# A change to a kernel

A Trainium2 kernel in Tile. Each change is traced through the code before it is run; then its result is given, and at the end why.

## The inputs

From the reference program:

~~~python
D_MODEL = 2048
BATCH = 1
SEQ = 256
DEPTH = 2
N_A_LAYERS = max(DEPTH // 2, 1)
N_B_LAYERS = DEPTH - N_A_LAYERS
SSM_EXPAND = 2
D_INNER = SSM_EXPAND * D_MODEL
SSM_HEAD_DIM = 64
SSM_HEADS = D_INNER // SSM_HEAD_DIM
SSM_GROUPS = 8
D_STATE = 128
D_CONV = 4
CHUNK = 128
GN = SSM_GROUPS * D_STATE
CONV_DIM = D_INNER + 2 * GN
D_IN_PROJ = D_INNER + CONV_DIM + SSM_HEADS
ATT_HEAD_DIM = 64
ATT_HEADS = D_MODEL // ATT_HEAD_DIM
KV_HEADS = 4
Q_PER_KV = ATT_HEADS // KV_HEADS
Q_WIDTH = ATT_HEADS * ATT_HEAD_DIM
KV_WIDTH = KV_HEADS * ATT_HEAD_DIM
WINDOW = 128
ROT_DIM = ATT_HEAD_DIM // 4
ROPE_THETA = 500000.0
ALPHA = (2.0 * DEPTH) ** 0.25
BETA = (8.0 * DEPTH) ** -0.25
EPS = 1e-5
kernel_name = "yoco_mamba2_swa_sink_hybrid"
~~~

The reference program's inputs, by name, type and shape:

~~~text
x: float32 [1, 256, 2048]
positions: int32 [1, 256]
ln_g: float32 [2, 2048]
ln_b: float32 [2, 2048]
a_w_in: float32 [1, 2048, 10304]
a_conv_w: float32 [1, 4, 6144]
a_conv_b: float32 [1, 6144]
a_dt_bias: float32 [1, 64]
a_log: float32 [1, 64]
a_d: float32 [1, 64]
a_norm_w: float32 [1, 4096]
a_w_out: float32 [1, 4096, 2048]
kv_w: float32 [2048, 512]
kv_b: float32 [512]
b_w_in: float32 [1, 2048, 4096]
b_q_bias: float32 [1, 2048]
b_sinks: float32 [1, 32]
b_w_out: float32 [1, 2048, 2048]
~~~

## The kernel

This version passes the check below.

~~~python
import math
from contextlib import ExitStack
import concourse.bass as bass
import concourse.tile as tile
from concourse import mybir
from concourse._compat import with_exitstack
F32 = mybir.dt.float32
F32R = mybir.dt.float32r
I32 = mybir.dt.int32
U32 = mybir.dt.uint32
AF = mybir.ActivationFunctionType
ALU = mybir.AluOpType
AX = mybir.AxisListType
P = 128
S = 256
D = 2048
KT = D // P
NG = 8
DI = 4096
KT2 = DI // P
NHD = 64
EPS = 1e-5
NR, NH, NL = 5, 4, 4
AHEAD = 2
TD, TS, CB0 = 3, 5, 8
FIRST = [(0, 1), (1, 2), (2, 4), (4, 6), (6, 8), "h0", (8, 11), (11, 14), (14, 16), "h1"]
ORDER = [(0, 0, 1), (1, 0, 2), (0, 1, 4), (1, 2, 6), (0, 4, 8), (1, 6, 8), (2, 0, 8), (0, 8, 16), (1, 8, 16), (2, 8, 16)]
FW = 256 + 128 + 64
XK_AT = [13, 14, 15, 17]
ZPRI = 200
PRE = 1
CPRI = 0
OUT_AT = [[], [6, 7, 8, 9]] + [[4, 6, 8, 9]] * 5 + [[7]]
BLOCKS = list(range(10))
BLOCKS0 = [6, 7, 8, 9, 0, 1, 2, 3, 4, 5]
CB_AT, TR_AT, Y_AT, NSM = 4, 7, 9, 7
B_ORDER = [("q", 0), ("g", 0), ("q", 1), ("g", 1), ("o", 0), ("q", 2), ("g", 2), ("o", 1),
           ("q", 3), ("g", 3), ("o", 2), ("o", 3)]
RES_AT = [1, 2, 3, 4, 9, 10, 11, 12]
ALPHA = (2.0 * 2) ** 0.25
NEG = -1.0e30
TWO_PI = 2.0 * math.pi
CW1 = 6.28125
CW2 = 0.00193500518798828125
CW3 = TWO_PI - CW1 - CW2
ROUND = 12582912.0
QUANT = 1536.0
PC_CONV = 0
PC_D = PC_CONV + 48 * 5
PC_NW = PC_D + 32
PC_DTB = PC_NW + 32
PC_ALOG = PC_DTB + 1
PC_END = PC_ALOG + 1
@with_exitstack
def trunk(ctx: ExitStack, tc: tile.TileContext, A: dict, out: bass.AP, dbg=None):
    nc = tc.nc
    PSUM = bass.MemoryType.PSUM
    def pool(name, bufs=1, side=None, space=None, stack=ctx):
        kw = {"space": space} if space is not None else {}
        return stack.enter_context(
            tc.tile_pool(name=name, bufs=bufs, side=side, reuse_waits="tile", **kw)
        )
    cst = pool("cst")
    wp = pool("wp")
    mm_ps = pool("mm_ps", space=PSUM)
    ax_ps = pool("ax_ps", space=PSUM)
    dram = pool("dram", space=bass.MemoryType.DRAM)
    uid = [0]
    def nm(s):
        uid[0] += 1
        return f"{s}_{uid[0]}"
    def mm_tile():
        return mm_ps.tile([P, 512], F32, tag="mm", name=nm("mm"), bufs=4)
    def ax_tile():
        return ax_ps.tile([P, 512], F32, tag="ax", name=nm("ax"), bufs=4)
    cc = cst.tile([P, 896], F32, tag="cc", name="cc")
    ident = cc[:, 0:128]
    ones = cc[:, 128:256]
    mask_ssd = cc[:, 256:640]
    tri, anti = cc[:, 256:384], cc[:, 640:768]
    mask_a0 = cc[:, 768:896]
    pc = cst.tile([P, PC_END], F32, tag="pc", name="pc")
    eps_t = cst.tile([P, 1], F32, tag="eps", name="eps_t")
    nc.gpsimd.memset(eps_t[:], EPS)
    class Unit:
        __slots__ = ("h", "l", "parts")
        def tile(self, part, k):
            for a, k0, k1 in self.parts[part]:
                if k0 <= k < k1:
                    return a[:, (k - k0) * P : (k - k0 + 1) * P]
    WHOLE = [(0, 0, KT)]
    BROKEN = [[(0, 0, 1), (144, 1, KT)], [(1968, 0, 1), (16, 1, KT)]]
    def new_unit(places):
        u = Unit()
        u.parts = []
        for tag, n, pl in (("wh", NH, places[0]), ("wl", NL, places[1])):
            t = wp.tile([P, 2112], F32R, tag=tag, name=nm(tag), bufs=n)
            u.parts.append([(t[:, o : o + (k1 - k0) * P], k0, k1) for o, k0, k1 in pl])
        u.h, u.l = u.parts[0][0][0], u.parts[1][0][0]
        return u
    def load_half(u, src, c):
        raw = wp.tile([P, 1024], F32, tag="wr", name=nm("wr"), bufs=NR)
        nc.sync.dma_start(raw[:], src[:, c * 1024 : (c + 1) * 1024])
        return raw
    def split_half(u, raw, c, pin=False):
        for (h, k0, k1), (l, _, _) in zip(*u.parts):
            a, b = max(k0, 8 * c), min(k1, 8 * c + 8)
            if a < b:
                sl = slice((a - k0) * P, (b - k0) * P)
                v = raw[:, (a - 8 * c) * P : (b - 8 * c) * P]
                nc.scalar.activation(h[:, sl], v, AF.Copy)
                m = nc.vector.tensor_tensor(l[:, sl], v, h[:, sl].bitcast(F32), ALU.subtract)
                if pin:
                    tc.keep_in_program_order(m)
    def load_unit(src, places, pin=False):
        u = new_unit(places)
        raws = [load_half(u, src, c) for c in range(2)]
        for c in range(2):
            split_half(u, raws[c], c, pin)
        return u
    def load_first():
        us = [new_unit([WHOLE, WHOLE]) for _ in range(2)]
        raws = {}
        for piece in FIRST:
            if isinstance(piece, str):
                c = int(piece[1])
                split_half(us[1], load_half(us[1], A["wa"][1], c), c)
                continue
            k0, k1 = piece
            n = k1 - k0
            if k0 == 14:
                raw = ap.tile([P, 4 * S], F32, tag="rb", name=nm("first"), bufs=2)
            elif n < 3:
                raw = wp.tile([P, 1024], F32, tag="wr", name=nm("first"), bufs=NR)
            else:
                raw = ap.tile([P, 1536], F32, tag="e", name=nm("first"), bufs=2)
            raw = raw[:, : n * FW].rearrange("p (k c) -> p k c", c=FW)
            nc.sync.dma_start(raw, A["first"][:, k0:k1, :])
            h, l = [p[:, k0 * P : k1 * P].rearrange("p (k c) -> p k c", c=P) for p in (us[0].h, us[0].l)]
            for dh, dl, v in ((xH(k0, k1), xL(k0, k1), raw[:, :, :S]), (h, l, raw[:, :, S : S + P])):
                nc.scalar.activation(dh, v, AF.Copy)
                nc.vector.tensor_tensor(dl, v, dh.bitcast(F32), ALU.subtract)
            for k in range(k0, k1):
                raws[k] = raw[:, k - k0, :]
        return us, raws
    srcs = []
    def wo_srcs(name, j):
        return [A[name][j * 4 + i] for i in range(4)]
    for g in range(NG):
        for b in range(10):
            srcs.append(A["wa"][g * 10 + b])
            if g > 0 and b in OUT_AT[g]:
                srcs.append(A["wo"][(g - 1) * 4 + OUT_AT[g].index(b)])
        if g > 0:
            srcs += [A["wo"][(g - 1) * 4 + i] for i in range(len(OUT_AT[g]), 4)]
    srcs += wo_srcs("wo", NG - 1) + [A["wkv"][i] for i in range(4)]
    broken = set()
    for what, j in B_ORDER:
        if what == "g":
            broken.update(range(len(srcs), len(srcs) + 4))
        srcs += wo_srcs({"q": "wq", "g": "wg", "o": "wb"}[what], j)
    units = []
    used = [0]
    def load_next(n, pin=False):
        for _ in range(n):
            if len(units) == 4:
                nc.sync.dma_start(cc[:], A["cc"])
            if len(units) in XK_AT:
                i = XK_AT.index(len(units))
                v = xr[:, i % 2, i // 2 * 1024 : i // 2 * 1024 + 1024]
                tc.keep_in_program_order(
                    nc.sync.dma_start(v, A["xk"][:, i % 2, i // 2 * 1024 : i // 2 * 1024 + 1024])
                )
            units.append(load_unit(srcs[len(units)], BROKEN if len(units) in broken else [WHOLE, WHOLE], pin))
    def next_unit():
        load_next(min(used[0] + 1 + AHEAD, len(srcs)) - len(units))
        used[0] += 1
        return units[used[0] - 1]
    def mac(ps, ah, al, bh, bl, first, last, pin=False):
        for a, b, i in ((ah, bh, 0), (ah, bl, 1), (al, bh, 2)):
            m = nc.tensor.matmul(ps, a, b, start=first and i == 0, stop=last and i == 2)
            if pin:
                tc.keep_in_program_order(m)
    pending = []
    def later(n, fn):
        pending.append([n, fn])
    def tick():
        ready = []
        for it in list(pending):
            it[0] -= 1
            if it[0] <= 0:
                pending.remove(it)
                ready.append(it[1])
        for fn in ready:
            fn()
    def drain():
        while pending:
            tick()
    xp = pool("xp", side="right")
    xr = xp.tile([P, 2 * D + 120], F32, tag="xr", name="xr")[:, : 2 * D].rearrange("p (h d) -> p h d", h=2)
    a_stack = ExitStack()
    yp = pool("yp", stack=a_stack)
    w_stack = ExitStack()
    ap = pool("ap", stack=w_stack)
    class Split:
        def __init__(self, name, first, at0, at1):
            gap = (at1 - at0) % 256 // 4
            t = ap.tile([P, KT * S + 64], F32R, tag=name, name=name)
            a = at0 // 4
            b = a + first * S + gap
            self.first = first
            self.parts = [
                t[:, a : a + first * S].rearrange("p (k s) -> p k s", s=S),
                t[:, b : b + (KT - first) * S].rearrange("p (k s) -> p k s", s=S),
            ]
        def __call__(self, k0, k1):
            i = int(k0 >= self.first)
            assert i or k1 <= self.first
            o = self.first * i
            return self.parts[i][:, k0 - o : k1 - o, :]
    xH = Split("xH", 1, 0, 192)
    xL = Split("xL", 1, 64, 192)
    def pinned(m, pin):
        if pin:
            tc.keep_in_program_order(m)
    def out_unit(aH, aL, h, u, nb, first, rms=None, pin=False, c0=0, c1=512):
        ps = mm_tile()[:, : c1 - c0]
        hs = slice(h * P, (h + 1) * P)
        for k in range(4):
            ks = slice(k * 512 + c0, k * 512 + c1)
            pinned(nc.tensor.matmul(ps, aH[:, k, hs], u.h[:, ks], start=k == 0, stop=False), pin)
            pinned(nc.tensor.matmul(ps, aL[:, k, hs], u.h[:, ks], start=False, stop=False), pin)
            pinned(nc.tensor.matmul(ps, aH[:, k, hs], u.l[:, ks], start=False, stop=k == 3), pin)
        v = xr[:, h, nb * 512 + c0 : nb * 512 + c1]
        if first:
            nc.vector.scalar_tensor_tensor(v, v, ALPHA, ps, ALU.mult, ALU.add)
        elif rms is not None:
            nc.vector.scalar_tensor_tensor(v, ps, rms[:, h : h + 1], v, ALU.mult, ALU.add)
        else:
            nc.vector.tensor_tensor(v, v, ps, ALU.add)
    def out_last(aH, aL, stats, done):
        us = []
        for nb in range(4):
            us.append(next_unit())
            out_unit(aH, aL, 0, us[nb], nb, False)
            stats(0, nb)
            if nb == 0:
                out_unit(aH, aL, 1, us[nb], nb, False)
                stats(1, nb)
        done(0)
        for nb in range(1, 4):
            n = 256 if nb == 3 else 512
            for c0 in range(0, 512, n):
                out_unit(aH, aL, 1, us[nb], nb, False, None, False, c0, c0 + n)
                stats(1, nb, c0, c0 + n)
        done(1)
    def narrow(ps, u, k0, k1, pin=False):
        for k in range(k0, k1):
            ks = slice(k * P, (k + 1) * P)
            mac(
                ps[:, :S], u.h[:, ks], u.l[:, ks], xH(k, k + 1)[:, 0, :], xL(k, k + 1)[:, 0, :],
                k == 0, k == KT - 1, pin,
            )
    def first_products():
        us, raws = load_first()
        units.extend(us)
        nc.sync.dma_start(pc[:], A["pc"])
        pss = [mm_tile() for _ in range(3)]
        for i, k0, k1 in ORDER:
            if i:
                narrow(pss[i], us[i - 1], k0, k1, True)
                continue
            for k in range(k0, k1):
                for h in range(2):
                    tc.keep_in_program_order(
                        nc.tensor.matmul(
                            pss[0][64 * h : 64 * h + 64, :P], raws[k][:, S + P :], raws[k][:, h * P : (h + 1) * P],
                            start=k == 0, stop=k == KT - 1,
                        )
                    )
        return pss
    dtx = ap.tile([P, 2, NHD], F32, tag="dtx", name="dtx")
    rtk = ap.tile([P, 2, 2 * NHD], F32, tag="rtk", name="rtk")
    rscr = dram.tile([P, S], F32, tag="rscr", name="rscr")
    def make_dt(ps):
        f = [ap.tile([P, S], F32, tag="sm", name=nm("f"), bufs=NSM) for _ in range(5)]
        u, e, rec, z, w, q, dt, da = [x[:, i * P : (i + 1) * P] for x in f[:4] for i in range(2)]
        bias = pc[:, PC_DTB : PC_DTB + 1]
        aneg = ap.tile([P, 1], F32, tag="aneg", name="aneg")
        def first():
            nc.vector.tensor_scalar(u, ps[:, :P], bias, None, ALU.add)
            nc.scalar.activation(e, ps[:, :P], AF.Abs, bias=bias)
            nc.scalar.activation(e, e, AF.Exp, scale=-1.0)
            nc.scalar.activation(aneg[:], pc[:, PC_ALOG : PC_ALOG + 1], AF.Exp)
            nc.vector.tensor_scalar(aneg[:], aneg[:], -1.0, None, ALU.mult)
            nc.vector.tensor_scalar(rec, e, 0.5, 1.0, ALU.mult, ALU.add)
            nc.vector.reciprocal(rec, rec)
            nc.vector.tensor_tensor(z, e, rec, ALU.mult)
            nc.vector.scalar_tensor_tensor(w, z, 0.25, z, ALU.mult, ALU.mult)
            nc.vector.tensor_scalar(q, w, 1.0 / 15.0, None, ALU.mult)
        def second():
            ops = nc.vector
            for d in (13.0, 11.0, 9.0, 7.0, 5.0, 3.0):
                tc.keep_in_program_order(ops.scalar_tensor_tensor(q, q, 1.0 / d, w, ALU.add, ALU.mult))
            tc.keep_in_program_order(ops.scalar_tensor_tensor(q, q, 1.0, z, ALU.add, ALU.mult))
            tc.keep_in_program_order(ops.scalar_tensor_tensor(dt, u, 0.0, q, ALU.max, ALU.add))
            return third
        def third():
            ops = nc.vector
            sums = f[4][:].rearrange("p (k t) -> p k t", k=2)
            hi, lo, one = rec, q, u
            nc.gpsimd.memset(one, 1.0)
            tc.keep_in_program_order(ops.tensor_scalar(da, dt, aneg[:], None, ALU.mult))
            tc.keep_in_program_order(ops.tensor_scalar(hi, da, QUANT, None, ALU.add))
            tc.keep_in_program_order(ops.tensor_scalar(hi, hi, QUANT, None, ALU.subtract))
            tc.keep_in_program_order(ops.tensor_tensor(lo, da, hi, ALU.subtract))
            for k, v in enumerate((hi, lo)):
                tc.keep_in_program_order(
                    ops.tensor_tensor_scan(sums[:, k, :], one, v, 0.0, ALU.mult, ALU.add)
                )
            tot = ap.tile([P, 2], F32, tag="tot", name="tot")
            nc.scalar.copy(tot[64:128, :], sums[0:64, :, P - 1])
            for k in range(2):
                nc.vector.tensor_scalar(
                    sums[64:128, k, :], sums[64:128, k, :], tot[64:128, k : k + 1], None, ALU.add
                )
            nc.scalar.activation(z, sums[:, 1, :], AF.Exp)
            for h in range(2):
                r, t = slice(64 * h, 64 * h + 64), slice(h * P, (h + 1) * P)
                nc.scalar.dma_start(rscr[0:64, t], sums[r, 0, :])
                nc.scalar.dma_start(rscr[64:128, t], z[r])
            return sums, dt, f[3]
        return first, second
    def turn_dt(sums, dt, q):
        pt = ax_tile()
        for i, v in enumerate((sums[:, 0, :], sums[:, 1, :], dt)):
            nc.tensor.transpose(pt[:, i * P : (i + 1) * P], v, ident)
        nc.scalar.copy(
            rtk[:].rearrange("p c (k h) -> p k c h", k=2),
            pt[:, :256].rearrange("p (k c h) -> p k c h", k=2, c=2),
        )
        elo = q[:]
        nc.scalar.activation(
            elo[:, :128].rearrange("p (c h) -> p c h", c=2), rtk[:, :, 64:128], AF.Exp, scale=-1.0
        )
        nc.vector.tensor_tensor(
            dtx[:], pt[:, 256:384].rearrange("p (c h) -> p c h", c=2),
            elo[:, :128].rearrange("p (c h) -> p c h", c=2), ALU.mult,
        )
    def conv_silu(ps, t, dst):
        def w(i):
            c = PC_CONV + t * 5 + i
            return pc[:, c : c + 1]
        a = ap.tile([P, S], F32, tag="cv", name=nm("cv"), bufs=3)
        with tc.high_priority(CPRI):
            nc.scalar.activation(a[:], ps[:, :S], AF.Identity, scale=w(3), bias=w(4))
            for sft in (1, 2, 3):
                nc.vector.scalar_tensor_tensor(
                    a[:, sft:], ps[:, : S - sft], w(3 - sft), a[:, sft:], ALU.mult, ALU.add
                )
        nc.scalar.activation(dst, a[:], AF.Tanh)
        nc.vector.scalar_tensor_tensor(dst, dst, 1.0, a[:], ALU.add, ALU.mult)
    rbs = {}
    es = {}
    els = {}
    def scale_x(i):
        v = xr[:, i % 2, i // 2 * 1024 : i // 2 * 1024 + 1024]
        tc.keep_in_program_order(nc.scalar.activation(v, v, AF.Copy, scale=ALPHA))
    def load_decay(g, hf):
        rb = ap.tile([P, 4, S], F32, tag="rb", name=nm("rb"), bufs=2)
        h0 = g * 8 + hf * 4
        sp = g > 1 or (g, hf) == (0, 1)
        m = (nc.sync if sp else nc.gpsimd).dma_start(
            rb[:],
            rscr[h0 : h0 + 4, :]
            .rearrange("h q -> (h q)").partition_broadcast(P)
            .rearrange("p (h q) -> p h q", h=4),
        )
        if sp and g < 2:
            tc.keep_in_program_order(m)
        rbs[g, hf] = rb
    def load_low(g):
        el = ap.tile([P, 4, S], F32, tag="el", name=nm("el"), bufs=1)
        rows = rscr[64 + g * 8 : 64 + g * 8 + 8, :].rearrange("(i r) q -> r i q", r=2)
        for r in range(2):
            m = (nc.gpsimd if g == 1 else nc.sync).dma_start(
                el[64 * r : 64 * r + 64, :, :], rows[r].partition_broadcast(64)
            )
            if g == 0:
                tc.keep_in_program_order(m)
        els[g] = el
    def sum_decay(g, hf):
        rb = rbs[g, hf]
        h0 = g * 8 + hf * 4
        e = ap.tile([P, 4, 384], F32, tag="e", name=nm("e"), bufs=2)
        for h in range(4):
            for c, cols in ((0, slice(0, 256)), (1, slice(256, 384))):
                m = nc.scalar.activation(
                    e[:, h, cols], rb[:, h, c * P :], AF.Relu, scale=-1.0, bias=rtk[:, c, h0 + h : h0 + h + 1]
                )
                if g < 2:
                    tc.keep_in_program_order(m)
        es[g, hf] = e
    def exp_decay(g, hf):
        e = es[g, hf]
        nc.scalar.activation(e[:], e[:], AF.Exp, scale=-1.0)
    class G:
        pass
    gs = [G() for _ in range(NG)]
    def in_b(g, ps):
        gs[g].bt = ap.tile([P, S], F32, tag="bt", name=nm("bt"), bufs=1)
        conv_silu(ps, g * 6, gs[g].bt[:])
    def in_c(g, ps):
        gs[g].ct = ap.tile([P, S], F32, tag="ct", name=nm("ct"), bufs=1)
        conv_silu(ps, g * 6 + 1, gs[g].ct[:])
    def in_xs(g, i, ps):
        xs = ap.tile([P, S], F32, tag="sm", name=nm("xs"), bufs=NSM)
        conv_silu(ps, g * 6 + 2 + i, xs[:])
        gs[g].__dict__.setdefault("xs", {})[i] = xs
    def in_z(g, i, ps):
        z = ap.tile([P, S], F32, tag="zz", name=nm("z"), bufs=4)
        with tc.high_priority(ZPRI):
            nc.scalar.activation(z[:], ps[:, :S], AF.Tanh, scale=0.5)
            nc.vector.scalar_tensor_tensor(z[:], z[:], 1.0, ps[:, :S], ALU.add, ALU.mult)
        gs[g].__dict__.setdefault("z", {})[i] = z
    def cb(g):
        st = gs[g]
        cbm = ap.tile([P, 384], F32, tag="cbm", name=nm("cbm"), bufs=1)
        ps = ax_tile()
        nc.tensor.matmul(ps[:, :256], st.bt[:, :128], st.ct[:], start=True, stop=True)
        nc.tensor.matmul(ps[:, 256:384], st.bt[:, 128:], st.ct[:, 128:], start=True, stop=True)
        nc.vector.tensor_tensor(cbm[:], ps[:, :384], mask_ssd, ALU.mult)
        st.cbm = cbm
    def by_cb(g, hf):
        e = es[g, hf]
        nc.vector.tensor_tensor(e[:], e[:], gs[g].cbm[:].unsqueeze(1).to_broadcast([P, 4, 384]), ALU.mult)
    def tr(g):
        st = gs[g]
        st.xd = {}
        for k in range(2):
            ps = ax_tile()
            for i in (2 * k, 2 * k + 1):
                for c in range(2):
                    o = (i % 2) * S + c * P
                    nc.tensor.transpose(ps[:, o : o + P], st.xs[i][:, c * P : (c + 1) * P], ident)
            for i in (2 * k, 2 * k + 1):
                o = (i % 2) * S
                xd = ap.tile([P, 2, 2, 64], F32, tag="xd", name=nm("xd"), bufs=4)
                hh = g * 8 + 2 * i
                nc.vector.tensor_tensor(
                    xd[:], ps[:, o : o + S].rearrange("p (c h d) -> p c h d", c=2, h=2),
                    dtx[:, :, hh : hh + 2].unsqueeze(3).to_broadcast([P, 2, 2, 64]), ALU.mult,
                )
                st.xd[i] = xd
    def ymm(g):
        st = gs[g]
        st.yz = ap.tile([P, 4, S], F32, tag="yz", name=nm("yz"), bufs=1)
        for k in range(2):
            ps = ax_tile()
            for i in (2 * k, 2 * k + 1):
                o = (i % 2) * S
                xd = st.xd[i]
                for c in range(2):
                    cols = slice(o + c * P, o + S)
                    for r in range(2):
                        e = es[g, i // 2][:, 2 * (i % 2) + r, :]
                        nc.tensor.matmul(
                            ps[64 * r : 64 * r + 64, cols], xd[:, c, r, :], e[:, 256:] if c else e[:, :256],
                            start=c == 0, stop=c == 1,
                        )
            two = slice(2 * k, 2 * k + 2)
            nc.vector.tensor_tensor(
                st.yz[:, two, :], ps[:].rearrange("p (i q) -> p i q", i=2), els[g][:, two, :], ALU.mult
            )
            for i in (2 * k, 2 * k + 1):
                col = PC_D + g * 4 + i
                v = st.yz[:, i, :]
                nc.vector.scalar_tensor_tensor(v, st.xs[i][:], pc[:, col : col + 1], v, ALU.mult, ALU.add)
    def gate(g, i):
        st = gs[g]
        v = st.yz[:, i, :]
        nc.gpsimd.tensor_tensor(v, v, st.z[i][:], ALU.mult)
        q = ap.tile([P, S], F32, tag="sm", name=nm("sq"), bufs=NSM)
        nc.gpsimd.tensor_tensor(q[:], v, v, ALU.mult)
        if i == 0:
            st.ss = q
        else:
            nc.gpsimd.tensor_tensor(st.ss[:], st.ss[:], q[:], ALU.add)
        if i == 0:
            st.y = (
                yp.tile([P, 4, S], F32R, tag="yH", name=nm("yH"), bufs=2),
                yp.tile([P, 4, S], F32R, tag="yL", name=nm("yL"), bufs=2),
            )
        yH, yL = st.y
        c = PC_NW + g * 4 + i
        nc.scalar.activation(yH[:, i, :], v, AF.Copy, scale=pc[:, c : c + 1])
        nc.vector.scalar_tensor_tensor(
            yL[:, i, :], v, pc[:, c : c + 1], yH[:, i, :].bitcast(F32), ALU.mult, ALU.subtract
        )
    def norm(g):
        st = gs[g]
        ps = ax_tile()
        for h in range(2):
            nc.tensor.matmul(
                ps[:, h : h + 1], st.ss[:, h * P : (h + 1) * P], ones[:, 0:1], start=True, stop=True
            )
        r = yp.tile([P, 32], F32, tag="rms", name=nm("r"), bufs=2)[:, :2]
        nc.scalar.activation(r, ps[:, :2], AF.Ln, scale=1.0 / 2048.0, bias=eps_t[:])
        nc.scalar.activation(r, r, AF.Exp, scale=-0.5)
        st.rms = r
    def group(g):
        for b in range(10):
            u = next_unit()
            if g == 0 and b < 2:
                ps = first_ps[b + 1]
            else:
                ps = mm_tile()
                narrow(ps, u, 0, KT)
            k = BLOCKS0[b] if g == 0 else BLOCKS[b]
            if k >= 6:
                in_z(g, k - 6, ps)
            elif k >= 2:
                in_xs(g, k - 2, ps)
            else:
                (in_b, in_c)[k](g, ps)
            for fn, *a in plan.pop(10 * g + b, ()):
                fn(*a)
            if b in OUT_AT[g]:
                out_units(g - 1, [OUT_AT[g].index(b)])
        if g == NG - 1:
            out_units(g - 1, [1])
            out_units(g - 1, [2, 3])
            for t in sorted(plan):
                for fn, *a in plan[t]:
                    fn(*a)
        elif g > 0:
            out_units(g - 1, range(len(OUT_AT[g]), 4))
    def out_units(g, nbs):
        for nb in nbs:
            u = next_unit()
            for h in range(2):
                out_unit(*gs[g].y, h, u, nb, False, gs[g].rms)
    first_ps = first_products()
    dt_first, dt_second = make_dt(first_ps[0])
    dt_first()
    load_next(1, True)
    dt_sums = dt_second()
    load_next(1, True)
    dts = dt_sums()
    load_next(1, True)
    load_decay(0, 0)
    for c0, c1 in ((PC_CONV, PC_CONV + 240), (PC_NW, PC_NW + 32)):
        nc.vector.tensor_scalar(pc[:, c0:c1], pc[:, c0:c1], 0.5, None, ALU.mult)
    cs = cst.tile([P, 2, 8], F32, tag="cs", name="cs")
    sn = cst.tile([P, 2, 8], F32, tag="sn", name="sn")
    def rotary():
        posi = ap.tile([P, 2], I32, tag="posi", name="posi")
        tc.keep_in_program_order(nc.gpsimd.dma_start(posi[:], A["pos"]))
        inv = ap.tile([P, 8], F32, tag="inv", name="inv")
        tc.keep_in_program_order(nc.gpsimd.dma_start(inv[:], A["inv"]))
        posf = ap.tile([P, 2], F32, tag="posf", name="posf")
        nc.vector.tensor_copy(posf[:], posi[:])
        ang = ap.tile([P, 2, 8], F32, tag="ang", name="ang")
        nn = ap.tile([P, 2, 8], F32, tag="nn", name="nn")
        for h in range(2):
            nc.vector.tensor_scalar(ang[:, h, :], inv[:], posf[:, h : h + 1], None, ALU.mult)
        nc.vector.tensor_scalar(nn[:], ang[:], 1.0 / TWO_PI, None, ALU.mult)
        nc.vector.tensor_scalar(nn[:], nn[:], ROUND, None, ALU.add)
        nc.vector.tensor_scalar(nn[:], nn[:], ROUND, None, ALU.subtract)
        for c in (CW1, CW2, CW3):
            nc.vector.scalar_tensor_tensor(ang[:], nn[:], -c, ang[:], ALU.mult, ALU.add)
        nc.scalar.activation(sn[:], ang[:], AF.Sin)
        sh = ap.tile([P, 2, 8], F32, tag="sh", name="sh")
        nc.scalar.activation(sh[:], ang[:], AF.Sin, scale=0.5)
        nc.vector.tensor_tensor(sh[:], sh[:], sh[:], ALU.mult)
        nc.vector.tensor_scalar(cs[:], sh[:], -2.0, 1.0, ALU.mult, ALU.add)
    plan = {}
    def at(t, fn, *a):
        plan.setdefault(t, []).append((fn, *a))
    at(38, rotary)
    for g in range(NG):
        t = 10 * g
        if g == 0:
            at(TD, turn_dt, *dts)
            at(4, load_decay, 0, 1)
            at(8, load_low, 0)
            steps = TS
            pos = dict(cb=CB0, tr=12, y=13, norm=16)
        elif g == 1:
            at(10, load_decay, 1, 0)
            at(10, load_decay, 1, 1)
            at(15, load_low, 1)
            steps = 13
            pos = dict(cb=6, tr=TR_AT, y=Y_AT, norm=10 + CB_AT)
        else:
            at(t - 5, load_decay, g, 0)
            at(t - 5, load_decay, g, 1)
            at(t, load_low, g)
            steps = t - 1
            pos = dict(cb=CB_AT, tr=TR_AT, y=Y_AT, norm=10 + CB_AT)
        wide = g == 0
        if g != 1:
            at(steps, sum_decay, g, 0)
        at(steps + 1, exp_decay, g, 0)
        at(steps + 1 + wide, sum_decay, g, 1)
        at(steps + 2 + wide, exp_decay, g, 1)
        at(t + pos["cb"], cb, g)
        for hf in range(2):
            at(t + pos["cb"] + hf, by_cb, g, hf)
        at(t + pos["tr"], tr, g)
        at(t + pos["y"], ymm, g)
        if g == 0:
            at(13, sum_decay, 1, 0)
        for i in range(4):
            at(t + pos["y"], gate, g, i)
        at(t + pos["norm"], norm, g)
    for i in range(4):
        at(14 + i // 2, scale_x, i)
    for g in range(NG):
        group(g)
    w_stack.close()
    x1_stack = ExitStack()
    x1s = pool("x1s", side="right", stack=x1_stack)
    x1H = x1s.tile([P, KT, S], F32R, tag="x1H", name="x1H")
    x1L = x1s.tile([P, KT, S], F32R, tag="x1L", name="x1L")
    def norm_stats(st, h, nb, c0=0, c1=512):
        nc.vector.bn_stats(st[:, h, nb + (c0 > 0), :], xr[:, h, nb * 512 + c0 : nb * 512 + c1])
    def norm_scale(lp, st, h, n=4):
        mv = lp.tile([P, 2], F32, tag="mv", name=nm("mv"), bufs=2)
        nc.vector.bn_aggr(mv[:], st[:, h, :n, :])
        rs = lp.tile([P, 1], F32, tag="rs", name=nm("rs"), bufs=2)
        nc.scalar.activation(rs[:], mv[:, 1:2], AF.Ln, bias=eps_t[:])
        nc.scalar.activation(rs[:], rs[:], AF.Exp, scale=-0.5)
        return mv, rs
    lp = pool("lp", side="right", stack=x1_stack)
    s2 = ExitStack()
    x1p = pool("x1p", stack=s2)
    gbc = lp.tile([P, 2, KT], F32, tag="gbc", name="gbc")
    nc.gpsimd.dma_start(gbc[:], A["gbc"])
    st1 = lp.tile([P, 2, 4, 6], F32, tag="st", name="st1")
    def center(h):
        mv, rs = norm_scale(lp, st1, h)
        nmr = lp.tile([P, 1], F32, tag="nmr", name=nm("nmr"), bufs=2)
        nc.vector.tensor_scalar(nmr[:], mv[:, 0:1], rs[:], -1.0, ALU.mult, ALU.mult)
        for c in range(4):
            v = xr[:, h, c * 512 : (c + 1) * 512]
            if c % 2:
                nc.scalar.activation(v, v, AF.Identity, scale=rs[:], bias=nmr[:])
            else:
                nc.vector.tensor_scalar(v, v, mv[:, 0:1], rs[:], ALU.subtract, ALU.mult)
    def turn_x1(h, c, tp, tag, bufs):
        ps = ax_tile()
        for k in range(4):
            pinned(
                nc.tensor.transpose(
                    ps[:, k * P : (k + 1) * P], xr[:, h, c * 512 + k * P : c * 512 + (k + 1) * P], ident
                ), True,
            )
        x1 = tp.tile([P, 512], F32, tag=tag, name=nm("x1"), bufs=bufs)[:].rearrange("p (k t) -> p k t", k=4)
        for k in range(4):
            v, g_, b_ = ps[:, k * P : (k + 1) * P], *[gbc[:, i, c * 4 + k : c * 4 + k + 1] for i in range(2)]
            if c % 2:
                nc.vector.tensor_scalar(x1[:, k, :], v, g_, b_, ALU.mult, ALU.add)
            else:
                nc.scalar.activation(x1[:, k, :], v, AF.Identity, scale=g_, bias=b_)
        dst = (slice(None), slice(c * 4, c * 4 + 4), slice(h * P, (h + 1) * P))
        nc.scalar.activation(x1H[dst], x1, AF.Copy)
        nc.vector.tensor_tensor(x1L[dst], x1, x1H[dst].bitcast(F32), ALU.subtract)
    if PRE:
        tc.keep_in_program_order(nc.scalar.preload_act_table_set("natural_log_exp_and_others"))
    us = {}
    yHL, rms = gs[NG - 1].y, gs[NG - 1].rms
    for h, nb in ((0, 0), (1, 0), (0, 1), (0, 2), (0, 3), (1, 1), (1, 2), (1, 3)):
        if h == 0:
            us[nb] = next_unit()
        out_unit(*yHL, h, us[nb], nb, False, rms, True)
        norm_stats(st1, h, nb)
        if nb == 3:
            center(h)
        for c in {(1, 2): (0, 1), (1, 3): (2, 3)}.get((h, nb), ()):
            turn_x1(0, c, x1p, "x1", 2)
    s2.close()
    a_stack.close()
    bp = pool("bp")
    snk = bp.tile([P, 64], F32, tag="snk", name="snk")[:, :32]
    nc.gpsimd.dma_start(snk, A["snk"].partition_broadcast(P))
    def bias_row(src):
        t = bp.tile([P, 512], F32, tag="bias", name=nm("bias"), bufs=2)
        nc.gpsimd.dma_start(t[:], src.partition_broadcast(P))
        return t
    def rope(v, h, n):
        c = cs[:, h : h + 1, :].to_broadcast([P, n, 8])
        s = sn[:, h : h + 1, :].to_broadcast([P, n, 8])
        t = bp.tile([P, 4, 8, 8], F32, tag="rt", name=nm("rt"), bufs=1)
        x1, x2 = v[:, :, 0:8], v[:, :, 8:16]
        a, b, d, e = [t[:, i, :n, :] for i in range(4)]
        nc.vector.tensor_tensor(a, x1, c, ALU.mult)
        nc.vector.tensor_tensor(b, x2, s, ALU.mult)
        nc.vector.tensor_tensor(d, x2, c, ALU.mult)
        nc.vector.tensor_tensor(e, x1, s, ALU.mult)
        nc.vector.tensor_tensor(x1, a, b, ALU.subtract)
        nc.vector.tensor_tensor(x2, d, e, ALU.add)
    def x_stat(ps, h, u, ui, pin=False):
        for k in range(4):
            kk = ui * 4 + k
            ks = slice(k * 512, (k + 1) * 512)
            hs = slice(h * P, (h + 1) * P)
            pinned(nc.tensor.matmul(ps[:], x1H[:, kk, hs], u.h[:, ks], start=kk == 0, stop=False), pin)
            pinned(nc.tensor.matmul(ps[:], x1L[:, kk, hs], u.h[:, ks], start=False, stop=False), pin)
            pinned(nc.tensor.matmul(ps[:], x1H[:, kk, hs], u.l[:, ks], start=False, stop=kk == KT - 1), pin)
    kT = bp.tile([P, 4, S], F32, tag="kT", name="kT")
    vt = bp.tile([P, 2, S], F32, tag="vt", name="vt")
    kvb = bias_row(A["kvb"])
    kv_u = []
    for h in range(2):
        ps = mm_tile()
        for ui in range(4):
            if h == 0:
                kv_u.append(next_unit())
            x_stat(ps, h, kv_u[ui], ui, h == 0)
            if h == 0:
                for c in ((), (), (0, 1), (2, 3))[ui]:
                    turn_x1(1, c, bp, "pt", 4)
        kd = bp.tile([P, 4, 2, 64], F32, tag="qt", name=nm("kd"), bufs=2)
        nc.vector.tensor_tensor(
            kd[:, :, 0, :], ps[:, :256].rearrange("p (j d) -> p j d", j=4),
            kvb[:, :256].rearrange("p (j d) -> p j d", j=4), ALU.add,
        )
        nc.vector.tensor_tensor(vt[:, h, :], ps[:, 256:], kvb[:, 256:], ALU.add)
        rope(kd[:, :, 0, :], h, 4)
        nc.gpsimd.tensor_copy(kd[:, :, 1, :], kd[:, :, 0, :])
        def ktr(h=h, kd=kd):
            pt = ax_tile()
            for j in range(4):
                nc.tensor.transpose(
                    pt[:, j * P : (j + 1) * P], kd[:, j, :, :].rearrange("p a d -> p (a d)"), ident
                )
            nc.scalar.copy(kT[:, :, h * P : (h + 1) * P], pt[:].rearrange("p (j t) -> p j t", j=4))
        later(2, ktr)
    def residual(c, h):
        if h == 0:
            for i, n in enumerate(("lng", "lnb")):
                gb1[i] = bp.tile([P, 512], F32, tag=f"gb{i}", name=nm("gb1"), bufs=1)
                nc.gpsimd.dma_start(gb1[i][:], A[n][0, c * 512 : (c + 1) * 512].partition_broadcast(P))
        v = xr[:, h, c * 512 : (c + 1) * 512]
        tc.keep_in_program_order(nc.vector.tensor_tensor(v, v, gb1[0][:], ALU.mult))
        nc.vector.tensor_tensor(v, v, gb1[1][:], ALU.add)
    gb1 = {}
    for c in range(4):
        for h in range(2):
            later(RES_AT[2 * c + h], lambda c=c, h=h: residual(c, h))
    qT = {}
    sg = {}
    os_ = {}
    def q_block(j):
        pss = [mm_tile(), mm_tile()]
        qb = bias_row(A["qb"][j * 512 : (j + 1) * 512])
        for ui in range(4):
            u = next_unit()
            for h in range(2):
                x_stat(pss[h], h, u, ui)
            tick()
        for h in range(2):
            qt = bp.tile([P, 8, 64], F32, tag="qt", name=nm("qt"), bufs=2)
            qf = qt[:].rearrange("p a d -> p (a d)")
            nc.vector.tensor_tensor(qf, pss[h][:], qb[:], ALU.add)
            rope(qt[:], h, 8)
            def qtr(h=h, qf=qf):
                pt = ax_tile()
                for p_ in range(4):
                    nc.tensor.transpose(
                        pt[:, p_ * P : (p_ + 1) * P], qf[:, p_ * P : (p_ + 1) * P], ident
                    )
                q2 = bp.tile([P, 4, P], F32, tag="qT", name=nm("qT"), bufs=2)
                nc.scalar.activation(
                    q2[:], pt[:].rearrange("p (a t) -> p a t", a=4), AF.Copy, scale=0.125
                )
                qT[j, h] = q2
            later(1, qtr)
    def gate_block(j):
        t = bp.tile([P, 4, S], F32, tag="sg", name=nm("sg"), bufs=2)
        sg[j] = t
        for p_ in range(4):
            u = next_unit()
            ps = mm_tile()
            for k in range(KT):
                mac(ps[:, :S], u.tile(0, k), u.tile(1, k), x1H[:, k, :], x1L[:, k, :], k == 0, k == KT - 1)
            tick()
            nc.scalar.activation(t[:, p_, :], ps[:, :S], AF.Tanh, scale=0.5)
            nc.vector.scalar_tensor_tensor(
                t[:, p_, :], t[:, p_, :], 1.0, ps[:, :S], ALU.add, ALU.mult
            )
    def attend(j, h):
        nk = P * (h + 1)
        q2 = qT[j, h]
        p = bp.tile([P, 8, P], F32, tag=f"p{h}", name=nm("p"), bufs=1)
        per = 512 // nk
        for b in range(0, 4, per):
            pss = [ax_tile(), ax_tile()]
            for i in range(per):
                for par in range(2):
                    rows = slice(64 * par, 64 * par + 64)
                    nc.tensor.matmul(
                        pss[par][:, i * nk : (i + 1) * nk], q2[rows, b + i, :], kT[rows, j, :nk],
                        start=True, stop=True,
                    )
            for par in range(2):
                v = p[:, par * 4 + b : par * 4 + b + per, :]
                if h == 0:
                    nc.vector.tensor_tensor(
                        v, pss[par][:].rearrange("p (a k) -> p a k", a=per),
                        mask_a0.unsqueeze(1).to_broadcast([P, per, P]), ALU.add,
                    )
                    continue
                two = pss[par][:].rearrange("p (a c k) -> p a c k", a=per, c=2)
                nc.scalar.copy(v, two[:, :, 1, :])
                nc.vector.copy_predicated(
                    v, mask_a0.bitcast(U32).unsqueeze(1).to_broadcast([P, per, P]), two[:, :, 0, :]
                )
        sk = snk[:, j * 8 : j * 8 + 8]
        sm = bp.tile([P, 8, 8], F32, tag="sm", name=nm("sm"), bufs=2)
        mx, ng, rs, es, ri = [sm[:, i, :] for i in range(5)]
        nc.vector.tensor_reduce(mx, p[:], AX.X, ALU.max)
        nc.vector.tensor_tensor(mx, mx, sk, ALU.max)
        nc.vector.tensor_scalar(ng, mx, -1.0, None, ALU.mult)
        nc.vector.tensor_tensor(es, sk, ng, ALU.add)
        nc.scalar.activation(es, es, AF.Exp)
        for r in range(8):
            nc.scalar.activation(
                p[:, r, :], p[:, r, :], AF.Exp, bias=ng[:, r : r + 1], accum_out=rs[:, r : r + 1]
            )
        nc.vector.tensor_tensor(rs, rs, es, ALU.add)
        nc.vector.reciprocal(ri, rs)
        nc.vector.tensor_tensor(p[:], p[:], ri.unsqueeze(2).to_broadcast([P, 8, P]), ALU.mult)
        pts = {}
        def turn_p():
            for par in range(2):
                pt = ax_tile()
                for a in range(4):
                    nc.tensor.transpose(pt[:, a * P : (a + 1) * P], p[:, par * 4 + a, :], ident)
                for kc in range(h + 1):
                    t = bp.tile([P, 512], F32, tag="pt", name=nm("pt"), bufs=4)
                    if h:
                        nc.vector.tensor_tensor(
                            t[:].rearrange("p (a q) -> p a q", a=4), pt[:].rearrange("p (a q) -> p a q", a=4),
                            (anti, tri)[kc].unsqueeze(1).to_broadcast([P, 4, P]), ALU.mult,
                        )
                    elif par:
                        nc.scalar.copy(t[:], pt[:])
                    else:
                        nc.vector.tensor_copy(t[:], pt[:])
                    pts[kc, par] = t
        def pv():
            ov = ax_tile()
            for kc in range(h + 1):
                for par in range(2):
                    nc.tensor.matmul(
                        ov[64 * par : 64 * par + 64, :], vt[:, kc, j * 64 : j * 64 + 64], pts[kc, par][:],
                        start=kc == 0, stop=kc == h,
                    )
            o = bp.tile([P, 4, P], F32, tag="o", name=nm("o"), bufs=1)
            hs = slice(h * P, (h + 1) * P)
            nc.vector.scalar_tensor_tensor(
                o[:], ov[:].rearrange("p (a t) -> p a t", a=4), 0.5, sg[j][:, :, hs], ALU.mult, ALU.mult
            )
            if j not in os_:
                os_[j] = (
                    bp.tile([P, 4, S], F32R, tag="oH", name=nm("oH"), bufs=2),
                    bp.tile([P, 4, S], F32R, tag="oL", name=nm("oL"), bufs=2),
                )
            oH, oL = os_[j]
            nc.scalar.activation(oH[:, :, hs], o[:], AF.Copy)
            nc.vector.tensor_tensor(oL[:, :, hs], o[:], oH[:, :, hs].bitcast(F32), ALU.subtract)
        last = j == 3
        later(3, turn_p)
        later(4 if last or h else 6, pv)
        if h == 0:
            later(1 if last else 3, lambda: attend(j, 1))
    for what, j in B_ORDER[:-1]:
        if what == "q":
            q_block(j)
            later(2, lambda j=j: attend(j, 0))
        elif what == "g":
            gate_block(j)
        else:
            for nb in range(4):
                u = next_unit()
                for h in range(2):
                    out_unit(*os_[j], h, u, nb, j == 0)
                tick()
    drain()
    x1_stack.close()
    gp = pool("gp", side="right")
    gb2 = [gp.tile([P, D], F32, tag=f"gb{i}", name=f"gb2_{i}") for i in range(2)]
    nc.gpsimd.dma_start(gb2[0][:], A["lng"][1].partition_broadcast(P))
    nc.gpsimd.dma_start(gb2[1][:], A["lnb"][1].partition_broadcast(P))
    st2 = bp.tile([P, 2, 5, 6], F32, tag="st", name="st2")
    def done2(h):
        mv, rs = norm_scale(bp, st2, h, 4 + h)
        if h:
            dg = bp.tile([P, P], F32, tag="dg", name="dg")
            ends = (512, 512, 256, 0)
            pss = [ax_tile()[:, :n] for n in ends[:3]]
            for c, ps in enumerate(pss):
                nc.tensor.matmul(ps, ident, gb2[1][:, c * 512 : c * 512 + ends[c]], start=True, stop=False)
            nc.scalar.activation(dg[:], ident, AF.Copy, scale=rs[:])
            ts = []
            for c in range(4):
                sl = slice(c * 512, (c + 1) * 512)
                t = bp.tile([P, 512], F32, tag="pt", name=nm("t"), bufs=4)
                nc.vector.scalar_tensor_tensor(
                    t[:], xr[:, h, sl], mv[:, 0:1], gb2[0][:, sl], ALU.subtract, ALU.mult
                )
                ts.append(t)
                if ends[c]:
                    sl = slice(c * 512, c * 512 + ends[c])
                    nc.tensor.matmul(pss[c], dg[:], t[:, : ends[c]], start=False, stop=True)
                    nc.scalar.copy(xr[:, h, sl], pss[c])
                    nc.scalar.dma_start(out[h * P : (h + 1) * P, sl], xr[:, h, sl])
            for c in (3, 2):
                sl = slice(c * 512 + ends[c], (c + 1) * 512)
                nc.vector.scalar_tensor_tensor(
                    xr[:, h, sl], ts[c][:, ends[c] :], rs[:], gb2[1][:, sl], ALU.mult, ALU.add
                )
                nc.sync.dma_start(out[h * P : (h + 1) * P, sl], xr[:, h, sl])
            return
        for c in range(4):
            sl = slice(c * 512, (c + 1) * 512)
            v = xr[:, h, sl]
            t = bp.tile([P, 512], F32, tag="pt", name=nm("t"), bufs=4)
            nc.vector.scalar_tensor_tensor(
                t[:], v, mv[:, 0:1], gb2[0][:, sl], ALU.subtract, ALU.mult
            )
            nc.scalar.activation(t[:], t[:], AF.Copy, scale=rs[:])
            nc.gpsimd.tensor_tensor(v, t[:], gb2[1][:, sl], ALU.add)
            nc.sync.dma_start(out[h * P : (h + 1) * P, sl], v)
    if PRE:
        tc.keep_in_program_order(nc.scalar.preload_act_table_set("natural_log_exp_and_others"))
    out_last(*os_[3], lambda *a: norm_stats(st2, *a), done2)
def _layout(inputs):
    import numpy as np
    f = {k: np.asarray(v) for k, v in inputs.items()}
    c = np.ascontiguousarray
    a = {}
    x = f["x"][0]
    a["xt"] = c(x.T.reshape(KT, P, S).transpose(1, 0, 2))
    a["xk"] = c(x.reshape(2, P, D).transpose(1, 0, 2))
    def wstat(w):
        k, n = w.shape
        return c(w.reshape(k // P, P, n // P, P).transpose(2, 1, 0, 3).reshape(n // P, P, k))
    def xstat(w, per, n):
        k, m = w.shape
        return c(
            w.reshape(k // (per * P), per, P, m // n, n).transpose(3, 0, 2, 1, 4).reshape(-1, P, per * n)
        )
    w = f["a_w_in"][0]
    o_xs, o_b, o_c, o_dt = DI, 2 * DI, 2 * DI + 1024, 2 * DI + 2048
    order = []
    for g in range(NG):
        blk = [o_b + g * P, o_c + g * P]
        blk += [o_xs + g * 512 + i * P for i in range(4)]
        blk += [g * 512 + i * P for i in range(4)]
        order += [blk[k] for k in (BLOCKS0 if g == 0 else BLOCKS)]
    cols = np.concatenate([np.arange(s, s + P) for s in order])
    a["wa"] = wstat(w[:, cols])
    wdt = w[:, o_dt:].reshape(KT, P, NHD).transpose(1, 0, 2)
    a["first"] = np.concatenate([a.pop("xt"), a["wa"][0].reshape(P, KT, P), wdt], 2)
    conv = np.concatenate([f["a_conv_w"][0], f["a_conv_b"]], 0)
    corder = []
    for g in range(NG):
        corder += [o_b - DI + g * P, o_c - DI + g * P] + [g * 512 + i * P for i in range(4)]
    cv = np.stack([conv[:, s : s + P] for s in corder], 0).transpose(2, 0, 1).reshape(P, 240)
    dsk = np.repeat(f["a_d"][0], 64).reshape(32, P).T
    nw = f["a_norm_w"][0].reshape(32, P).T
    two = lambda v: np.concatenate([v, v])[:, None]
    a["pc"] = c(np.concatenate([cv, dsk, nw, two(f["a_dt_bias"][0]), two(f["a_log"][0])], 1))
    wo = f["a_w_out"][0]
    a["wo"] = xstat(wo, 4, 512).reshape(4, NG, P, 2048).transpose(1, 0, 2, 3).reshape(32, P, 2048)
    a["lng"], a["lnb"] = f["ln_g"], f["ln_b"]
    a["gbc"] = c(np.stack([f[k][0].reshape(KT, P).T for k in ("ln_g", "ln_b")], 1))
    a["wkv"] = xstat(f["kv_w"], 4, 512)
    a["kvb"] = f["kv_b"]
    wi = f["b_w_in"][0]
    a["wq"] = xstat(wi[:, :D], 4, 512)
    a["wg"] = wstat(wi[:, D:])
    a["qb"] = f["b_q_bias"][0]
    a["snk"] = f["b_sinks"][0].reshape(4, 4, 2).transpose(0, 2, 1).reshape(32)
    wb = f["b_w_out"][0]
    a["wb"] = xstat(wb, 4, 512).reshape(4, 4, P, 2048).transpose(1, 0, 2, 3).reshape(16, P, 2048)
    a["pos"] = c(f["positions"][0].reshape(2, P).T)
    inv = (np.float64(500000.0) ** (-np.arange(0, 16, 2) / 16.0)).astype(np.float32)
    a["inv"] = np.tile(inv[None], (P, 1))
    i = np.arange(P)
    cc = np.zeros((P, 896), np.float32)
    cc[:, 0:128] = np.eye(P)
    cc[:, 128:256] = 1.0
    tri = (i[None, :] >= i[:, None]).astype(np.float32)
    cc[:, 256:384] = tri
    cc[:, 384:512] = 1.0
    cc[:, 512:640] = tri
    cc[:, 640:768] = 1.0 - tri
    cc[:, 768:896] = np.where(i[None, :] <= i[:, None], 0.0, NEG)
    a["cc"] = cc
    return {k: c(v) for k, v in a.items()}
def kernel(**inputs):
    import concourse.bacc as _bacc
    import concourse.tile as _tile
    from concourse import mybir as _mybir
    from concourse.bass_utils import run_bass_kernel_spmd as _run
    nc = _bacc.Bacc("TRN2", target_bir_lowering=False, num_devices=1)
    arrays, args = {}, {}
    for name, a in _layout(inputs).items():
        arrays[f"in_{name}"] = a
        args[name] = nc.dram_tensor(
            f"in_{name}", a.shape, _mybir.dt.from_np(a.dtype), kind="ExternalInput"
        ).ap()
    out = nc.dram_tensor("out_0", (S, D), _mybir.dt.float32, kind="ExternalOutput").ap()
    with _tile.TileContext(nc) as tc:
        trunk(tc, args, out)
    r = _run(nc, [arrays], core_ids=[0])
    return r.results[0]["out_0"].reshape(1, S, D)
~~~

## The check

Each version is built for the chip and then run in the instruction-level simulator with its race detector on. The run must end, and the outputs must be finite and agree with the reference within bounds. A version can fail by a data race, a semaphore race, a deadlock, NaN or inf, wrong values, a read of memory that it has not written, or a refusal by the build. The simulator fills memory that was never written with NaN and refuses most reads of bytes that still belong to an earlier tile. Tile gives a tile its slot at its first write; tiles of one tag take their slots in the order in which the code first writes them, while other ready work may be reordered; a deadlock over slots is found when the kernel is built.

## Change 1, to the kernel above

~~~diff
--- before.py
+++ after.py
@@ -26,7 +26,7 @@
 FIRST = [(0, 1), (1, 2), (2, 4), (4, 6), (6, 8), "h0", (8, 11), (11, 14), (14, 16), "h1"]
 ORDER = [(0, 0, 1), (1, 0, 2), (0, 1, 4), (1, 2, 6), (0, 4, 8), (1, 6, 8), (2, 0, 8), (0, 8, 16), (1, 8, 16), (2, 8, 16)]
 FW = 256 + 128 + 64
-XK_AT = [13, 14, 15, 17]
+XK_AT = [13, 14, 15, 16]
 ZPRI = 200
 PRE = 1
 CPRI = 0
@@ -578,6 +578,8 @@
     def at(t, fn, *a):
         plan.setdefault(t, []).append((fn, *a))
     at(38, rotary)
+    for i, t in enumerate((11, 12, 13, 14)):
+        at(t, scale_x, i)
     for g in range(NG):
         t = 10 * g
         if g == 0:
@@ -614,8 +616,6 @@
         for i in range(4):
             at(t + pos["y"], gate, g, i)
         at(t + pos["norm"], norm, g)
-    for i in range(4):
-        at(14 + i // 2, scale_x, i)
     for g in range(NG):
         group(g)
     w_stack.close()
~~~

### Trace

1. The diff, in order.
 - `XK_AT` becomes `[13, 14, 15, 16]`: piece 3 of `xk` is loaded into `xr` just before unit 16 instead of unit 17, on the sync queue.
 - New `at(t, scale_x, i)` for t = 11, 12, 13, 14, registered before the group loop: ACT scales `xr` quarters in place.
 - The old registration (pieces 0, 1 at 14 and pieces 2, 3 at 15, registered last) is removed. No tag, shape or PSUM bank changes.

2. Is each `xr` quarter loaded in the code before it is scaled? Count the units. `units.extend(us)` gives 2, and three `load_next(1, True)` calls give 5. `next_unit` raises the count to `used[0] + 1 + AHEAD`, that is used + 3. At t = 0, used = 0, so the range is 3 - 5 = -2 and nothing is loaded. At t = 2 the target is 5, again nothing. At t = 3 the target is 6, so unit 5 is loaded. At t = 9 the target is 12. `OUT_AT[0]` is empty, so group 0 makes exactly ten calls. At t = 10, used = 10 and the target is 13: unit 12 is loaded, with no piece.

3. The critical trips follow.
 - t = 11: used = 11, target 14, `len(units)` is 13: piece 0 loaded, then `scale_x(0)`.
 - t = 12: target 15, length 14: piece 1, then `scale_x(1)`.
 - t = 13: target 16, length 15: piece 2, then `scale_x(2)`.
 - t = 14: target 17, length 16: piece 3, then `scale_x(3)`.
 In `group`, `u = next_unit()` comes before `plan.pop`, so every DMA is traced ahead of its reader. With the old value 17, piece 3 would have been loaded at t = 15, after the new t = 14 scaling. The first hunk closes that.

4. Do source and scale name the same bytes? Both use `xr[:, i % 2, i // 2 * 1024 : i // 2 * 1024 + 1024]`. `XK_AT.index` gives 0, 1, 2, 3 for 13, 14, 15, 16. The quarters are (h0, 0:1024), (h1, 0:1024), (h0, 1024:2048), (h1, 1024:2048), which are disjoint and cover all of `xr`. Each is scaled once, since the old loop is gone.

5. Could an accumulation into `xr` precede its scaling? The first is `out_units(0, [0])` at b = 6 of group 1, t = 16, since `OUT_AT[1]` is `[6, 7, 8, 9]`. It needs `gs[0].rms`, set by `norm` at 16 in the plan that is popped just before. The last scaling is at t = 14, so `tensor_tensor(v, v, ps, ALU.add)` sees scaled data. Tracked accesses of the `xr` tile order DVE behind ACT.

6. Are the plan keys reached? `plan = {}` and `at` are defined above the new loop, and the keys 11 to 14 are popped in group 1, b = 1 to 4. The loop variable `t` is reassigned at `t = 10 * g`, while the earlier value was already stored as a key. `i` was stored as an argument.

7. What changes beside the pinned ACT work? At t = 13 the list is now `scale_x(2)`, then `ymm`, `sum_decay(1, 0)` and gates, the exact order among the last ones being unaffected by the diff. At t = 14 `scale_x(3)` precedes `exp_decay(1, 0)` and `sum_decay(1, 1)`. Can ACT block on a DMA that itself needs later ACT work? Piece 2 on sync follows unit 14's two `wr` loads. With five `wr` slots, those wait on splits of older halves, traced in earlier `load_half`/`split_half` steps. The unit's `wh` slot comes from unit 10, consumed at t = 10. All of these lie before `scale_x(2)` in the code.

8. The same for piece 3: it follows unit 15, whose `wh` slot comes from unit 11, read by `narrow` at t = 11. `sum_decay(1, 1)` is now traced behind `scale_x(3)`, but piece 3's DMA needs no `e` or `rb` slot. The pin on the DMA keeps it between unit 15 and unit 16. Every edge points backward, so no cycle forms.

9. Is the ordering from DMA to ACT sound on the chip? The Trainium skill's DMA page says the full completion increment means the data has landed; Tile generates that wait. `AF.Copy` with an immediate scale on fp32 SBUF was already the instruction used, so operands are legal. The external source `A["xk"]` has no writer in the kernel.

10. Weighing: the riskiest new access is `scale_x(3)` at t = 14, reading the quarter that used to load at t = 15. It closes on `XK_AT = [13, 14, 15, 16]` together with the target of 17 at that trip. What remains open is only the scheduler's treatment of pins, for which no backward-breaking edge was found. The forecast is a pass with unchanged values.

Verdict before the run: it passes the check (chance of passing: 93 in 100).

### Result

The version passed the check.

## Why change 1 passed

A near version read memory that it had not written, or went out of bounds:

~~~text
RuntimeError: Attempt to read data for sbuf tensor xr_76 (id: 9) accessed memory that's uninitialized
~~~

From that version to this one:

~~~diff
--- before.py
+++ after.py
@@ -27,5 +27,5 @@
 ORDER = [(0, 0, 1), (1, 0, 2), (0, 1, 4), (1, 2, 6), (0, 4, 8), (1, 6, 8), (2, 0, 8), (0, 8, 16), (1, 8, 16), (2, 8, 16)]
 FW = 256 + 128 + 64
-XK_AT = [13, 14, 15, 17]
+XK_AT = [13, 14, 15, 16]
 ZPRI = 200
 PRE = 1
@@ -579,5 +579,5 @@
         plan.setdefault(t, []).append((fn, *a))
     at(38, rotary)
-    for i, t in enumerate((11, 11, 12, 13)):
+    for i, t in enumerate((11, 12, 13, 14)):
         at(t, scale_x, i)
     for g in range(NG):
~~~

The weak place is the distance between loading a quarter of `xr` and scaling it in place. `next_unit()` brings the unit count to `used[0] + 1 + AHEAD`, so position t loads unit t + 2. A quarter is loaded only when `len(units) in XK_AT`, just before that unit. With `XK_AT = [13, 14, 15, 16]` the four quarters are issued at t = 11, 12, 13, 14, and the new loop puts `scale_x` 0 to 3 at the same four positions. In `group`, `u = next_unit()` stands before `plan.pop`, so each DMA is traced ahead of its reader and Tile makes the reader wait.

The near version had `[13, 14, 15, 17]` with scaling at 11, 11, 12, 13. At t = 11 only piece 0 had been loaded, yet `scale_x(1)` followed at once. `scale_x(2)` at 12 and `scale_x(3)` at 13 also preceded their loads, at 13 and 15. The message names `xr_76` as uninitialized, which fits; it does not name the instruction, and `scale_x(1)` is the likely first one. The deciding rule comes from the code and the message: a read traced before the write has no writer to wait for.

The other end holds too: the first addition into `xr` comes at t = 16, after the last scaling at 14.

The trace in hindsight. The forecast was right. Step 3 decided it, by running t = 11 to 14 and placing each load in front of its scaling. It also showed that with 17 kept, piece 3 would load only at t = 15, too late for the scaling at 14. Step 5 names the wrong instruction: `out_units` passes `gs[g].rms`, so the addition into `xr` at t = 16 is `scalar_tensor_tensor(v, ps, rms[:, h : h + 1], v, ALU.mult, ALU.add)`, not `tensor_tensor(v, v, ps, ALU.add)`; its conclusion about the order stands. Step 8's words that the pin "keeps it between unit 15 and unit 16" rest on a guess about the builder, since the `load_half` transfers carry no pin. The passing run settles the open doubt of step 10 for this build: the scheduler accepted the pinned order without deadlock, and the simulator met no unwritten `xr` bytes. Nothing about the chip follows from that run.

To carry over. When an in-place operation on a buffer loaded piece by piece is moved earlier, work out for each piece the position where its load is traced and the position of its first reader, including the order of the two within one position.
